# A change to a kernel

A Trainium2 kernel in raw Bass for eight cores. Each change is traced through the code before it is run; then its result is given, and at the end why.

## The inputs

From the reference program:

~~~python
D_MODEL = 1024
BATCH = 16
SEQ = 2048
DEPTH = 1
D_RNN = D_MODEL
H_R = 16
DH_R = D_RNN // H_R
RG_C = 8.0
CONV_W = 4
D_M = D_MODEL
H_M = 4
DH_M = D_M // H_M
CHUNK = 128
IN_SIZES = [D_RNN, D_RNN, D_M, D_M, D_M, H_M, H_M, D_MODEL, D_MODEL]
D_IN = sum(IN_SIZES)
EPS = 1e-6
def setup_inputs(seed: int = 0) -> dict:
    key = jax.random.key(seed)
    ks = jax.random.split(key, 24)
    L = DEPTH
    nrm = lambda k, shape, scale: jax.random.normal(k, shape, jnp.float32) * scale
    u = jax.random.uniform(ks[9], (L, D_RNN), jnp.float32, minval=0.9, maxval=0.999)
    s = u ** (1.0 / RG_C)
    rg_lambda = jnp.log(s) - jnp.log1p(-s)
    ml_b_f = jnp.broadcast_to(jnp.linspace(3.0, 6.0, H_M, dtype=jnp.float32), (L, H_M)) + nrm(ks[16], (L, H_M), 0.01)
    return {
        "x": nrm(ks[0], (BATCH, SEQ, D_MODEL), 1.0),
        "g_pre": 1.0 + nrm(ks[1], (L, D_MODEL), 0.05),
        "w_in": nrm(ks[2], (L, D_MODEL, D_IN), D_MODEL ** -0.5),
        "rg_conv_w": nrm(ks[3], (L, CONV_W, D_RNN), CONV_W ** -0.5),
        "rg_conv_b": nrm(ks[4], (L, D_RNN), 0.02),
        "rg_w_a": nrm(ks[5], (L, H_R, DH_R, DH_R), DH_R ** -0.5),
        "rg_b_a": nrm(ks[6], (L, D_RNN), 0.02),
        "rg_w_x": nrm(ks[7], (L, H_R, DH_R, DH_R), DH_R ** -0.5),
        "rg_b_x": nrm(ks[8], (L, D_RNN), 0.02),
        "rg_lambda": rg_lambda,
        "ml_conv_w": nrm(ks[10], (L, CONV_W, D_M), CONV_W ** -0.5),
        "ml_conv_b": nrm(ks[11], (L, D_M), 0.02),
        "ml_w_q": nrm(ks[12], (L, H_M, DH_M, DH_M), DH_M ** -0.5),
        "ml_w_k": nrm(ks[13], (L, H_M, DH_M, DH_M), DH_M ** -0.5),
        "ml_w_v": nrm(ks[14], (L, H_M, DH_M, DH_M), DH_M ** -0.5),
        "ml_b_i": nrm(ks[15], (L, H_M), 0.1),
        "ml_b_f": ml_b_f,
        "ml_norm_g": 1.0 + nrm(ks[17], (L, D_M), 0.05),
        "ml_skip": 1.0 + nrm(ks[18], (L, D_M), 0.05),
        "w_branch_r": nrm(ks[19], (L, D_RNN, D_MODEL), D_RNN ** -0.5),
        "w_branch_m": nrm(ks[20], (L, D_M, D_MODEL), D_M ** -0.5),
        "w_out": nrm(ks[21], (L, D_MODEL, D_MODEL), D_MODEL ** -0.5),
        "g_post": 1.0 + nrm(ks[22], (L, D_MODEL), 0.05),
    }
~~~

## The kernel

This version passes the check below. Parts that the changes do not touch are left out, as marked.

~~~python
import numpy as np
from contextlib import ExitStack
import concourse.bass as bass
import concourse.mybir as mybir
from concourse.bass_utils import run_bass_kernel_spmd
F32 = mybir.dt.float32
BF16 = mybir.dt.bfloat16
ALU = mybir.AluOpType
AF = mybir.ActivationFunctionType
D = 1024
KC = 8
T = 512
NSUB = 4
H = 4
EPS = 1e-6
NRING = 14
NYR = 12
NYM = 12
MATS = ("rx", "rz", "mx", "mz", "mo", "gr", "gm", "br", "bm", "wo")
PV_GPRE, PV_RCB, PV_RBA, PV_RBX, PV_LAM, PV_MCB, PV_MNG, PV_MSK = range(8)
PV_RCW = 8
PV_MCW = 12
NPV = 16
class Queue:
    def __init__(self, eng, ride):
        self.eng = eng
        self.ride = ride
        self.passed = {}
        self.held = None
    def wait_ge(self, sem, value):
        if value <= 0 or self.passed.get(sem.name, 0) >= value:
            return
        self.passed[sem.name] = value
        if self.held is not None:
            self.eng.wait_ge(*self.held)
        self.held = (sem, value)
        if not self.ride:
            self.stand()
    def stand(self):
        if self.held is not None:
            self.eng.wait_ge(*self.held)
            self.held = None
    def on(self, inst):
        if self.held is not None:
            inst._wait_ge(*self.held)
            self.held = None
        return inst
    def act(self, out, in_, func, **kw):
        if "accum_out" in kw:
            self.stand()
        return self.on(self.eng.activation(out, in_, func, **kw))
    def tt(self, out, a, b, op):
        return self.on(self.eng.tensor_tensor(out, a, b, op))
    def ts(self, out, a, s1, s2, op0, op1=None):
        if s2 is None:
            return self.on(self.eng.tensor_scalar(out, a, s1, None, op0))
        return self.on(self.eng.tensor_scalar(out, a, s1, s2, op0, op1))
    def stt(self, out, a, s, b, op0, op1):
        return self.on(self.eng.scalar_tensor_tensor(out, a, s, b, op0, op1))
    def scan(self, out, d0, d1, init, op0, op1):
        return self.on(self.eng.tensor_tensor_scan(out, d0, d1, init, op0, op1))
    def cp(self, out, in_):
        return self.on(self.eng.tensor_copy(out, in_))
    def memset(self, ap, val):
        return self.on(self.eng.memset(ap, val))
    def dma(self, out, in_, **kw):
        self.stand()
        return self.eng.dma_start(out=out, in_=in_, **kw)
def units_of(step, t, i, s):
    if step in ("MX", "MZ", "RX", "RZ"):
        return (step.lower(), 2 * i + s, 1)
    if step == "MO" and s == 0:
        return ("mo", 2 * i, 2)
    if step in ("GR", "GM", "BR", "BM"):
        return (step.lower(), i, 1)
    if step == "WO" and i % 2 == 0:
        return ("wo", 4 * s, 4)
    return None
# ... lines 79 to 111 left out
def period(t, h, prev, gaps):
# ... lines 113 to 123 left out
    if prev:
        yield ("RB", *prev, 0)
        yield ("RB", *prev, 1)
    yield ("CV", t, h, 0)
    yield ("CV", t, h, 1)
    if t == 0:
        yield ("QW", t, h, 0)
    if prev:
        yield ("ET", *prev, 0)
    yield ("MZ", t, h, 0)
    yield ("RC", t, h, 0)
    yield ("MZ", t, h, 1)
    yield ("RC", t, h, 1)
    yield ("SC", t, h, 0)
    yield from gaps[0]
    yield ("QK", t, h, 0)
    yield from gaps[1]
    yield ("QK", t, h, 1)
    yield ("DM", t, h, 0)
    if prev:
        yield ("RZ", *prev, 0)
        yield ("RY", *prev, 0)
        yield ("RZ", *prev, 1)
        yield ("RY", *prev, 1)
    yield ("RG", t, h, 0)
    yield from gaps[2]
    yield ("RG", t, h, 1)
    yield ("DR", t, h, 0)
    yield ("RA", t, h, 0)
    yield ("KB", t, h, 0)
    yield ("VV", t, h, 0)
    yield from gaps[3]
    yield ("MO", t, h, 0)
    yield ("KB", t, h, 1)
    yield ("VV", t, h, 1)
    yield from gaps[4]
# ... lines 160 to 169 left out
    yield from gaps[9]
def steps(NT):
    for s in range(NSUB):
        yield ("X1", 0, 0, s)
# ... lines 174 to 214 left out
def build(NSEQ, S):
    NTILE = S // T
    NT = NSEQ * NTILE
    STEPS = list(steps(NT))
    nc = bass.Bass("TRN2", target_bir_lowering=False)
    es = ExitStack()
    def dram(name, shape, dt, kind):
        return nc.dram_tensor(name, list(shape), dt, kind=kind).ap()
# ... lines 223 to 230 left out
    cid_d = dram("c_ident", [128, 128], F32, "ExternalInput")
    cmask_d = dram("c_mask", [128, 128], F32, "ExternalInput")
    out_d = dram("out", [NSEQ * S, D], F32, "ExternalOutput")
    wbf_d = dram("wbf", [40, 2, 128, KC, 128], BF16, "Internal")
    def sb(name, shape, dt=F32):
        return es.enter_context(nc.sbuf_tensor("s_" + name, list(shape), dt))
    ring = sb("ring", [128, NRING, KC, 128], BF16)
    xt = sb("xt", [128, 3, D])
    xs = sb("xs", [128, D], BF16)
    junk = sb("junk", [128, T], BF16)
    xnT = sb("xnT", [128, 3, KC, T], BF16)
    gpost_bc = sb("gpost_bc", [128, D])
    ident = sb("ident", [128, 128], BF16)
    ident32 = sb("ident32", [128, 128])
    maskT = sb("maskT", [128, 128])
    ones4 = sb("ones4", [4, 128])
    one1 = sb("one1", [4, 1])
    neghalf = sb("neghalf", [128, 4])
    eye4bc = sb("eye4bc", [4, 4, 4])
    pv = sb("pv", [128, NPV, 8])
# ... lines 251 to 253 left out
    hbx = sb("hbx", [128, 8])
    ptmp = sb("ptmp", [128, 8])
    bif = sb("bif", [4, 2])
    nbf = sb("nbf", [4, 1])
    wqk = sb("wqk", [128, 8, 256], BF16)
    wv = sb("wv", [128, 8, 256], BF16)
    wa = sb("wa", [128, 8, 128], BF16)
    wx = sb("wx", [128, 8, 128], BF16)
    wif = sb("wif", [128, 8, 36], BF16)
    dgR = sb("dgR", [128, 2, 4, 128], BF16)
    dgM = sb("dgM", [128, 2, 4, 128], BF16)
    rxb = sb("rxb", [128, 2, 3 + T], BF16)
    mxb = sb("mxb", [128, 2, 3 + T], BF16)
    hisR = sb("hisR", [128, KC, 3], BF16)
    hisM = sb("hisM", [128, KC, 3], BF16)
    ss = sb("ss", [128, 4])
    ms = sb("ms", [128, 4])
    rstd = sb("rstd", [128, 4])
    ubf = sb("ubf", [128, 2, T], BF16)
    u32 = sb("u32", [128, 2, T])
    tr = sb("tr", [128, 2, T])
    ti = sb("ti", [128, 2, T])
    a_t = sb("a_t", [128, 2, T])
# ... lines 277 to 317 left out
    ps = es.enter_context(nc.psum_tensor("ps", [128, 8, 512], F32))
    def bank(b):
        return ps[:, b, :]
    def bank_bf(b):
        return ps[:, b, :].bitcast(BF16)
    def sem(name):
        return es.enter_context(nc.semaphore(name))
    ld_const, ld_wif, ld_wa, ld_wx, ld_wq, ld_wk, ld_wv = [
        sem(n) for n in ("ld_const", "ld_wif", "ld_wa", "ld_wx", "ld_wq", "ld_wk", "ld_wv")]
    ld_ring = [sem("ld_ring%d" % i) for i in range(NRING)]
    st_ring = [sem("st_ring%d" % i) for i in range(NRING)]
    ld_cast = [sem("ld_cast%d" % i) for i in range(NRING)]
    ld_gpost = sem("ld_gpost")
    ld_x = [sem("ld_x0"), sem("ld_x1"), sem("ld_x2"), sem("ld_x3")]
    ld_res = [sem("ld_res0"), sem("ld_res1")]
    st_out = [sem("st_out0"), sem("st_out1")]
    pe_xT, pe_if, pe_gt, pe_rx, pe_ru, pe_rg, pe_rz = [
        sem(n) for n in ("pe_xT", "pe_if", "pe_gt", "pe_rx", "pe_ru", "pe_rg", "pe_rz")]
    pe_mx, pe_mc, pe_mz, pe_q, pe_qw, pe_kb, pe_vv, pe_mo = [
        sem(n) for n in ("pe_mx", "pe_mc", "pe_mz", "pe_q", "pe_qw", "pe_kb", "pe_vv", "pe_mo")]
    pe_dc, pe_p, pe_hT, pe_gr, pe_br, pe_gm, pe_bm, pe_wo = [
        sem(n) for n in ("pe_dc", "pe_p", "pe_hT", "pe_gr", "pe_br", "pe_gm", "pe_bm", "pe_wo")]
    a_pt, a_ss, a_xs, a_lf, a_ex, a_u, a_ti, a_a, a_sq, a_tz = [
        sem(n) for n in ("a_pt", "a_ss", "a_xs", "a_lf", "a_ex", "a_u", "a_ti", "a_a", "a_sq", "a_tz")]
    a_c, a_cb, a_mz, a_q, a_v, a_to, a_C, a_hn, a_tf, a_ss2 = [
        sem(n) for n in ("a_c", "a_cb", "a_mz", "a_q", "a_v", "a_to", "a_C", "a_hn", "a_tf", "a_ss2")]
    v_set, v_ms, v_xnT, v_gst, v_g, v_gx, v_rh, v_wt, v_rxb, v_u, v_b, v_hs, v_hh, v_yr = [
        sem(n) for n in ("v_set", "v_ms", "v_xnT", "v_gst", "v_g", "v_gx", "v_rh", "v_wt", "v_rxb", "v_u", "v_b",
                         "v_hs", "v_hh", "v_yr")]
    v_mxb, v_qw, v_kb, v_wn, v_sm, v_C, v_hm, v_den, v_bn, v_mv, v_ep, v_nm, v_t1, v_ym = [
        sem(n) for n in ("v_mxb", "v_qw", "v_kb", "v_wn", "v_sm", "v_C", "v_hm", "v_den", "v_bn", "v_mv", "v_ep", "v_nm",
                         "v_t1", "v_ym")]
    v_y1, v_y2, v_yT, v_m2, v_ob = [sem(n) for n in ("v_y1", "v_y2", "v_yT", "v_m2", "v_ob")]
    p_set, p_rstd, p_dgR, p_hoR, p_hiR, p_dgM, p_hoM, p_hiM, p_c0, p_h0, p_scm, p_rs, p_rs2, p_out = [
        sem(n) for n in ("p_set", "p_rstd", "p_dgR", "p_hoR", "p_hiR", "p_dgM", "p_hoM", "p_hiM", "p_c0", "p_h0",
                         "p_scm", "p_rs", "p_rs2", "p_out")]
    ROUND = (0, 1, 2, 3, 6)
    BANK_L = (4, 7)
    BANK_DC = 5
    groups = []
    for st, t, i, s in STEPS:
        g = 4 * t + i
        n = 2 * g + s
        if st == "X3":
# ... lines 362 to 377 left out
        elif st == "KB":
            groups.append((("kb", n), [(v_kb, n + 1)]))
        elif st == "VV":
            groups.append((("vv", n), [(a_v, 2 * n + 2)]))
        elif st == "MO":
            groups.append((("mo", n), [(a_to, n + 1)]))
        elif st == "ET":
            groups.append((("hT", g), [(v_t1, 2 * g + 2)]))
        elif st == "RX":
            groups.append((("rx", n), [(v_rxb, n + 1)]))
        elif st == "RC":
            groups.append((("ru", n), [(a_u, 2 * n + 2)]))
        elif st == "RG":
            groups.append((("ra", n), [(a_ti, 2 * n + 1)]))
            groups.append((("ri", n), [(a_ti, 2 * n + 2)]))
        elif st == "RZ":
            groups.append((("rz", n), [(v_hh, n + 1)]))
        elif st == "GR":
            groups.append((("gr", t, i), [(a_tf, 16 * t + 2 * i + 1)]))
        elif st == "GM":
            groups.append((("gm", t, i), [(a_tf, 16 * t + 2 * i + 2)]))
# ... lines 399 to 404 left out
    BANK = {key: ROUND[k % 5] for k, (key, _) in enumerate(groups)}
    EMPTIED = {key: (groups[k - 5][1] if k >= 5 else []) for k, (key, _) in enumerate(groups)}
    def used_up(st, t, i, s):
        g = 4 * t + i
        n = 2 * g + s
        return {"MX": (pe_mx, n + 1), "MZ": (pe_mz, n + 1), "RX": (pe_rx, n + 1), "RZ": (pe_rz, n + 1),
                "MO": (pe_mo, 2 * g + 2), "GR": (pe_gr, 8 * t + i + 1), "GM": (pe_gm, 8 * t + i + 1),
                "BR": (pe_br, 8 * t + i + 1), "BM": (pe_bm, 8 * t + i + 1),
                "WO": (pe_wo, 8 * t + 2 * (i + 1) + s + 1)}[st]
    LAST_STEP = {(st, t, i, s): x for x, (st, t, i, s) in enumerate(STEPS)}
    SLOT, LOADED, LOADS_AT, STORES_AT, STORED, STORE_STEP = {}, {}, {}, {}, {}, {}
# ... lines 416 to 420 left out
    for x, (st, t, i, s) in enumerate(STEPS):
# ... lines 422 to 457 left out
    def slot_of(st, t, i, s):
        if st == "MO":
            s = 0
        elif st == "WO":
            i -= i % 2
        return SLOT[st, t, i, s]
    def loaded(st, t, i, s):
        if st == "MO":
            s = 0
        elif st == "WO":
            i -= i % 2
        return LOADED[st, t, i, s]
    def dsc(t, h, s):
        return dlt[:, t % 2, s * 4 + h:s * 4 + h + 1]
    def x_rows(k):
        if k < 4:
            return (xt[:, k, :] if k < 3 else obuf[:]), ld_x[k], 16
        return xt[:, 0, :], ld_x[0], 16 * (k - 2)
    def yr_slot(t, c):
        return (KC * t + c) % NYR
    def ym_slot(t, c):
        return (KC * t + c) % NYM
    def tensor_program(eng):
        q = Queue(eng, True)
        def mm(out, lhsT, rhs, start, stop):
            return q.on(eng.matmul(out, lhsT, rhs, start=start, stop=stop))
        def empty_bank(*key):
            for sem_, value in EMPTIED[key]:
                q.wait_ge(sem_, value)
            return bank(BANK[key])
        def proj(out, st, t, i, s, rhs):
            q.wait_ge(*loaded(st, t, i, s))
            w = ring[:, slot_of(st, t, i, s)]
            for k in range(KC):
                inst = mm(out, w[:, k, :], rhs(k), k == 0, k == KC - 1)
            return inst
        for st, t, i, s in STEPS:
# ... lines 495 to 498 left out
            def xn(k, t=t):
                return xnT[:, t % 3, k, :]
# ... lines 501 to 611 left out
                b = bank_bf(BANK["hT", g])
                for s2 in range(NSUB):
                    q.wait_ge(a_hn, 4 * g + s2 + 1)
                    for e in range(2):
                        inst = q.on(eng.transpose(b[:, e * 512 + s2 * 128:e * 512 + (s2 + 1) * 128],
                                                  hn[:, s2, e * 128:(e + 1) * 128], ident[:]))
                inst.then_inc(pe_hT, 1)
            elif st == "RX":
                proj(empty_bank("rx", n), st, t, i, s, xn).then_inc(pe_rx, 1)
            elif st == "RC":
                b = empty_bank("ru", n)
                q.wait_ge(v_rxb, n + 1)
                q.wait_ge(p_hiR, n + 1)
                q.wait_ge(p_dgR, n + 1)
                for jj in range(4):
                    inst = mm(b, dgR[:, s, jj, :], rxb[:, s, jj:jj + T], jj == 0, jj == 3)
                inst.then_inc(pe_ru, 1)
            elif st == "RG":
                q.wait_ge(ld_wa, 16)
                q.wait_ge(ld_wx, 16)
                q.wait_ge(a_u, 2 * n + 2)
                c = 2 * i + s
                mm(empty_bank("ra", n), wa[:, c, :], ubf[:, s, :], True, True).then_inc(pe_rg, 1)
                mm(empty_bank("ri", n), wx[:, c, :], ubf[:, s, :], True, True).then_inc(pe_rg, 1)
            elif st == "RZ":
                proj(empty_bank("rz", n), st, t, i, s, xn).then_inc(pe_rz, 1)
            elif st == "GR":
                proj(empty_bank("gr", t, i), st, t, i, s, xn).then_inc(pe_gr, 1)
            elif st == "GM":
                proj(empty_bank("gm", t, i), st, t, i, s, xn).then_inc(pe_gm, 1)
            elif st == "BR":
                q.wait_ge(v_yr, 8 * t + 8)
                proj(empty_bank("br", t, i), st, t, i, s, lambda k, t=t: yrT[:, yr_slot(t, k), :]).then_inc(pe_br, 1)
            elif st == "BM":
                q.wait_ge(v_ym, 8 * t + 8)
                proj(empty_bank("bm", t, i), st, t, i, s, lambda k, t=t: ymT[:, ym_slot(t, k), :]).then_inc(pe_bm, 1)
            elif st == "WO":
                q.wait_ge(v_yT, 8 * t + 8)
# ... lines 650 to 655 left out
    def scalar_program(eng):
        q = Queue(eng, True)
        q.wait_ge(ld_const, 64)
        q.act(ptmp[:], pv[:, PV_LAM, :], AF.Exp, scale=-1.0).then_inc(a_pt, 1)
        q.wait_ge(a_pt, 1)
        q.act(ptmp[:], ptmp[:], AF.Ln, bias=1.0).then_inc(a_pt, 1)
        for st, t, i, s in STEPS:
            g = 4 * t + i
# ... lines 664 to 666 left out
            if st == "X1":
                k = 4 * t + s
                xin, ld, value = x_rows(k)
                q.wait_ge(ld, value)
                q.wait_ge(v_ms, k - 3)
                q.wait_ge(a_ss, k)
                q.wait_ge(pe_xT, k)
# ... lines 674 to 699 left out
            elif st == "MZ":
                q.wait_ge(pe_mz, n + 1)
                q.wait_ge(v_ym, n - 1)
                q.act(szm[:, s, :], bank(BANK["mz", n]), AF.Silu).then_inc(a_mz, 1)
            elif st == "QK":
                q.wait_ge(pe_q, n + 1)
                q.act(qT[:, s, :], bank(BANK["q", n]), AF.Copy).then_inc(a_q, 1)
            elif st == "VV":
                q.wait_ge(pe_vv, n + 1)
                q.wait_ge(v_wt, 2 * t + 2)
                q.wait_ge(p_set, 2)
                for s2 in (2 * s, 2 * s + 1):
                    o = (s2 % 2) * 256
# ... lines 713 to 719 left out
            elif st == "LC":
                par = s % 2
                hc = i if par == 0 else H
                if s == 0 and t % NTILE == 0:
                    q.wait_ge(p_c0, 4 * (t // NTILE) + i + 1)
                elif s == 0:
                    q.wait_ge(v_C, 2 * (4 * (g - 4) + 4))
                else:
                    q.wait_ge(v_C, 2 * ns)
                q.wait_ge(pe_p, ns - 1)
                q.wait_ge(v_wt, 2 * t + 2)
                q.act(Cbf[:, par, :, 0:257], Cst[:, hc, :, 0:257], AF.Copy, scale=dsc(t, i, s)).then_inc(a_C, 1)
            elif st == "EH":
                q.wait_ge(v_nm, g + 1)
                q.wait_ge(pe_hT, g)
                for s2 in range(NSUB):
                    q.act(hn[:, s2, :], to_[:, s2, :], AF.Identity, bias=nmr[:, s2:s2 + 1],
                          scale=rs4[:, s2:s2 + 1]).then_inc(a_hn, 1)
            elif st == "RC":
                q.wait_ge(pe_ru, n + 1)
                q.wait_ge(pe_rg, 2 * (n - 1))
                q.act(ubf[:, s, :], bank(BANK["ru", n]), AF.Identity, bias=pv[:, PV_RCB, c:c + 1]).then_inc(a_u, 1)
                q.wait_ge(v_b, n - 1)
                q.act(u32[:, s, :], bank(BANK["ru", n]), AF.Identity, bias=pv[:, PV_RCB, c:c + 1]).then_inc(a_u, 1)
            elif st == "RG":
                q.wait_ge(pe_rg, 2 * n + 1)
                q.act(tr[:, s, :], bank(BANK["ra", n]), AF.Tanh, bias=hba[:, c:c + 1], scale=0.5).then_inc(a_ti, 1)
                q.wait_ge(pe_rg, 2 * n + 2)
                q.wait_ge(v_u, n - 1)
                q.act(ti[:, s, :], bank(BANK["ri", n]), AF.Tanh, bias=hbx[:, c:c + 1], scale=0.5).then_inc(a_ti, 1)
            elif st == "RA":
                for p in range(2):
                    m = 2 * g + p
                    cp = 2 * i + p
                    q.wait_ge(a_ti, 2 * m + 1)
                    q.wait_ge(v_hs, 2 * m - 3)
                    q.act(a_t[:, p, :], tr[:, p, :], AF.Exp, bias=cvh[:, cp:cp + 1], scale=cvh[:, cp:cp + 1]).then_inc(a_a, 1)
                    q.act(a2s[:, p, :], tr[:, p, :], AF.Exp, bias=cv1[:, cp:cp + 1], scale=cv1[:, cp:cp + 1]).then_inc(a_a, 1)
            elif st == "RS":
                for p in range(2):
                    q.wait_ge(a_a, 2 * (2 * g + p) + 2)
                    q.act(a2s[:, p, :], a2s[:, p, :], AF.Sqrt, bias=1.0, scale=-1.0).then_inc(a_sq, 1)
            elif st == "RZ":
                q.wait_ge(pe_rz, n + 1)
                q.wait_ge(v_yr, n - 1)
                q.act(tz[:, s, :], bank(BANK["rz", n]), AF.Tanh, scale=0.5).then_inc(a_tz, 1)
            elif st == "GR":
                q.wait_ge(pe_gr, 8 * t + i + 1)
                q.wait_ge(pe_gt, 2 * (t + 1) + 2 if t + 1 < NT else 0)
                q.wait_ge(v_y1, 8 * t + i)
                q.act(trm[:, 0, :], bank(BANK["gr", t, i]), AF.Tanh, scale=0.5).then_inc(a_tf, 1)
            elif st == "GM":
                q.wait_ge(pe_gm, 8 * t + i + 1)
                q.wait_ge(v_yT, 8 * t + i)
                q.act(trm[:, 1, :], bank(BANK["gm", t, i]), AF.Tanh, scale=0.5).then_inc(a_tf, 1)
            elif st == "WO":
                m = 8 * t + 2 * i + s
                q.wait_ge(pe_wo, m + 1)
                q.wait_ge(v_m2, 2 * (4 * t + i - 1))
                q.wait_ge(a_ss2, m)
                q.act(junk[:], bank(BANK["wo", t, i, s]), AF.Square,
                      accum_out=ss2[:, i % 2, s:s + 1]).then_inc(a_ss2, 1)
    def vector_program(eng):
        q = Queue(eng, True)
        q.wait_ge(ld_const, 64)
        q.cp(ident[:], ident32[:]).then_inc(v_set, 1)
        for c in range(4):
            inst = q.cp(eye4bc[:, c, :], ident32[0:4, 0:4])
        inst.then_inc(v_set, 1)
        q.wait_ge(a_pt, 2)
        q.ts(cv1[:], ptmp[:], -8.0, None, ALU.mult).then_inc(v_set, 1)
        q.ts(cvh[:], ptmp[:], -4.0, None, ALU.mult).then_inc(v_set, 1)
        q.ts(hba[:], pv[:, PV_RBA, :], 0.5, None, ALU.mult).then_inc(v_set, 1)
        q.ts(hbx[:], pv[:, PV_RBX, :], 0.5, None, ALU.mult).then_inc(v_set, 1)
        q.ts(nbf[:], bif[:, 1:2], -1.0, None, ALU.mult).then_inc(v_set, 1)
        for st, t, i, s in STEPS:
            g = 4 * t + i
# ... lines 797 to 800 left out
            if st == "X1":
                q.wait_ge(a_ss, 4 * t + s + 1)
                q.wait_ge(p_rstd, 4 * t + s - 3)
                q.ts(ms[:, s:s + 1], ss[:, s:s + 1], 1.0 / D, EPS, ALU.mult, ALU.add).then_inc(v_ms, 1)
            elif st == "X3":
                q.wait_ge(pe_xT, 4 * t + s + 1)
                q.wait_ge(pe_gm, 8 * (t - 2))
                q.tt(xnT[:, t % 3, :, s * 128:(s + 1) * 128], bank_bf(BANK["xT", t, s]).rearrange("p (k t) -> p k t", k=KC),
                     pv[:, PV_GPRE, :].unsqueeze(2).to_broadcast([128, KC, 128]), ALU.mult).then_inc(v_xnT, 1)
            elif st == "GB" and i == 0:
                if tl == 0:
                    q.wait_ge(v_g, 8 * t)
                    q.memset(Bc[:], 0.0).then_inc(v_gst, 1)
                    q.memset(Gext[:, 0:1], 0.0).then_inc(v_gx, 1)
                else:
                    q.wait_ge(v_g, 8 * t)
                    q.cp(Gext[:, 0:1], Gext[:, 4:5]).then_inc(v_gx, 1)
                q.wait_ge(a_lf, 2 * t + 2)
                q.wait_ge(p_set, 2)
                q.wait_ge(v_gst, seq + 1)
                q.wait_ge(v_yT, 8 * t - 8)
                q.scan(g_B, one1[:, 0:1].to_broadcast([4, T]), g_lf, Bc[:, 0:1], ALU.mult, ALU.subtract).then_inc(v_g, 1)
                q.wait_ge(v_g, 8 * t + 1)
                q.cp(Bc[:], g_B[:, T - 1:T]).then_inc(v_g, 1)
                q.wait_ge(pe_if, t + 1)
                q.stt(g_A, bank(BANK["gi", t])[0:4, :], bif[:, 0:1], g_B, ALU.add, ALU.subtract).then_inc(v_g, 1)
            elif st == "GB" and i == 1:
                q.wait_ge(v_g, 8 * t + 3)
                q.wait_ge(v_gx, t + 1)
                q.scan(g_lf, g_A, g_A, Gext[:, 0:1], ALU.max, ALU.max).then_inc(v_g, 1)
                q.wait_ge(v_g, 8 * t + 4)
                q.cp(Gext[:, 1:5].unsqueeze(2), g_lf.rearrange("p (c t) -> p c t", t=128)[:, :, 127:128]).then_inc(v_g, 1)
            elif st == "GB":
                q.wait_ge(v_g, 8 * t + 5)
                q.wait_ge(a_ex, 3 * t)
                q.tt(dl0[:], Gext[:, 0:4], Gext[:, 1:5], ALU.subtract).then_inc(v_g, 1)
                Rb = Gext[:, 1:5].unsqueeze(2).to_broadcast([4, 4, 128])
                q.tt(g_A.rearrange("p (c t) -> p c t", t=128), g_A.rearrange("p (c t) -> p c t", t=128), Rb,
                     ALU.subtract).then_inc(v_g, 1)
                q.tt(g_B.rearrange("p (c t) -> p c t", t=128), g_B.rearrange("p (c t) -> p c t", t=128), Rb,
                     ALU.add).then_inc(v_g, 1)
            elif st == "GD":
                q.wait_ge(a_ex, 3 * t + 1)
                q.wait_ge(v_set, 2)
                q.wait_ge(pe_gt, 2 * t)
                q.tt(rhsd[:], dl[:].unsqueeze(2).to_broadcast([4, 4, 4]), eye4bc[:], ALU.mult).then_inc(v_rh, 1)
            elif st == "GE":
                b = bank(BANK["gt", t])
                q.wait_ge(pe_gt, 2 * t + 2)
                q.wait_ge(a_C, 16 * (t - 1))
                q.wait_ge(a_v, 16 * (t - 1))
                q.wait_ge(v_den, 32 * (t - 1))
                q.cp(wtok[:, t % 2].rearrange("p c j -> p (c j)"), b[:, 0:32]).then_inc(v_wt, 1)
                q.cp(dlt[:, t % 2, :], b[:, 32:48]).then_inc(v_wt, 1)
            elif st == "MX":
                q.wait_ge(pe_mx, n + 1)
                q.wait_ge(p_hoM, n - 1)
                q.cp(mxb[:, s, 3:3 + T], bank(BANK["mx", n])).then_inc(v_mxb, 1)
            elif st == "RX":
                q.wait_ge(pe_rx, n + 1)
                q.wait_ge(p_hoR, n - 1)
                q.cp(rxb[:, s, 3:3 + T], bank(BANK["rx", n])).then_inc(v_rxb, 1)
            elif st == "QW":
                for e in range(2):
                    q.wait_ge(pe_qw, 2 * g + e + 1)
                    q.ts(wqk[:, 2 * i + e, :], bank(BANK["qw", 2 * g + e])[:, 0:256], 1.0 / 16.0, None,
                         ALU.mult).then_inc(v_qw, 1)
            elif st == "KB":
                q.wait_ge(pe_kb, n + 1)
                q.cp(kb[:, 2 * s:2 * s + 2, :].rearrange("p a b -> p (a b)"), bank_bf(BANK["kb", n])[:, 0:512]).then_inc(v_kb, 1)
                if s == 0:
                    q.wait_ge(v_wt, 2 * t + 2)
                    q.wait_ge(pe_p, 4 * g)
                    q.wait_ge(p_set, 2)
                    q.cp(wva[:, :, 256], wtok[:, t % 2, :, i]).then_inc(v_wn, 1)
            elif st == "L0":
                b = bank(BANK_L[s % 2])
                hc, hn_ = (i, H) if s % 2 == 0 else (H, i)
                q.wait_ge(pe_dc, ns + 1)
                q.wait_ge(pe_p, ns - 1)
                q.tt(smT[:, s % 2, :], b[:, 0:128], maskT[:], ALU.mult).then_inc(v_sm, 1)
                q.wait_ge(v_C, 2 * ns)
                q.wait_ge(a_C, ns)
                if s == 0 and tl == 0:
                    q.wait_ge(p_c0, 4 * seq + i + 1)
                q.wait_ge(v_wt, 2 * t + 2)
                q.stt(Cst[:, hn_, :, 256], Cst[:, hc, :, 256], dsc(t, i, s),
                      b[:, 400:404].rearrange("p (k t) -> p k t", t=2)[:, :, 0], ALU.mult, ALU.add).then_inc(v_C, 1)
                q.stt(Cst[:, hn_, :, 0:256], Cst[:, hc, :, 0:256], dsc(t, i, s),
                      bank(BANK_DC).rearrange("p (k e) -> p k e", k=2), ALU.mult, ALU.add).then_inc(v_C, 1)
            elif st == "L2":
                Pv = bank(BANK_L[s % 2])[:, 128:385]
                q.wait_ge(pe_p, ns + 1)
                q.wait_ge(a_to, 2 * g + s // 2 + 1)
                q.stt(to_[:, s, :], to_[:, s, :], 1.0, Pv[:, 0:256], ALU.add, ALU.mult).then_inc(v_hm, 1)
                q.ts(den[:, s:s + 1], Pv[:, 256:257], -1.0, wtok[:, t % 2, s, 4 + i:5 + i], ALU.mult, ALU.max).then_inc(v_den, 1)
                q.wait_ge(v_den, 2 * ns + 1)
                q.tt(den[:, s:s + 1], den[:, s:s + 1], Pv[:, 256:257], ALU.max).then_inc(v_den, 1)
                q.wait_ge(v_hm, ns + 1)
                q.on(eng.bn_stats(stats[:, s, :], to_[:, s, :])).then_inc(v_bn, 1)
                q.wait_ge(v_bn, ns + 1)
                q.on(eng.bn_aggr(mv[:, s, :], stats[:, s, :])).then_inc(v_mv, 1)
            elif st == "E0":
                q.wait_ge(v_den, 8 * g + 8)
                q.wait_ge(p_rs, g)
                q.tt(epsv[:], den[:], den[:], ALU.mult).then_inc(v_ep, 1)
                q.wait_ge(v_ep, 2 * g + 1)
                q.wait_ge(v_mv, 4 * g + 4)
                q.stt(epsv[:], epsv[:], 4.0 * EPS, mv[:, :, 1], ALU.mult, ALU.add).then_inc(v_ep, 1)
            elif st == "E1":
                q.wait_ge(p_rs, g + 1)
                q.wait_ge(a_hn, 4 * g)
                q.stt(nmr[:], mv[:, :, 0], -1.0, rs4[:], ALU.mult, ALU.mult).then_inc(v_nm, 1)
            elif st == "ET":
                b = bank_bf(BANK["hT", g])
                for e in range(2):
                    m = 2 * g + e
                    ce = 2 * i + e
                    q.wait_ge(pe_hT, g + 1)
                    q.wait_ge(p_scm, m + 1)
                    q.stt(scm[:, e, :], b[:, e * 512:(e + 1) * 512], pv[:, PV_MNG, ce:ce + 1], scm[:, e, :],
                          ALU.mult, ALU.add).then_inc(v_t1, 1)
                    q.wait_ge(v_t1, m + 1)
                    q.wait_ge(a_mz, m + 1)
                    q.wait_ge(pe_bm, 8 * ((8 * t + ce - NYM) // 8) + 8)
                    q.tt(ymT[:, ym_slot(t, ce), :], scm[:, e, :], szm[:, e, :], ALU.mult).then_inc(v_ym, 1)
            elif st == "RA":
                for p in range(2):
                    m = 2 * g + p
                    q.wait_ge(a_ti, 2 * m + 2)
                    q.wait_ge(a_u, 2 * m + 2)
                    q.stt(u32[:, p, :], ti[:, p, :], 1.0, u32[:, p, :], ALU.add, ALU.mult).then_inc(v_u, 1)
            elif st == "RB":
                q.wait_ge(a_sq, n + 1)
                q.wait_ge(v_u, n + 1)
                q.tt(a2s[:, s, :], a2s[:, s, :], u32[:, s, :], ALU.mult).then_inc(v_b, 1)
                q.wait_ge(v_b, n + 1)
                q.wait_ge(a_a, 2 * n + 2)
                if tl == 0:
                    q.wait_ge(p_h0, seq + 1)
                else:
                    q.wait_ge(v_hs, 2 * (n - 7))
                q.wait_ge(v_yr, n - 1)
                q.scan(hh[:, s, :], a_t[:, s, :], a2s[:, s, :], hst[:, c:c + 1], ALU.mult, ALU.add).then_inc(v_hs, 1)
                q.wait_ge(v_hs, 2 * n + 1)
                q.cp(hst[:, c:c + 1], hh[:, s, T - 1:T]).then_inc(v_hs, 1)
            elif st == "RY":
                q.wait_ge(a_tz, n + 1)
                q.wait_ge(v_hs, 2 * n + 2)
                q.stt(hh[:, s, :], bank(BANK["rz", n]), 0.25, hh[:, s, :], ALU.mult, ALU.mult).then_inc(v_hh, 1)
                q.wait_ge(v_hh, n + 1)
                q.wait_ge(pe_br, 8 * ((8 * t + c - NYR) // 8) + 8)
                q.stt(yrT[:, yr_slot(t, c), :], tz[:, s, :], 1.0, hh[:, s, :], ALU.add, ALU.mult).then_inc(v_yr, 1)
            elif st == "BR":
                m = 8 * t + i
                q.wait_ge(pe_br, m + 1)
                q.wait_ge(a_tf, 16 * t + 2 * i + 1)
                q.wait_ge(v_yT, m)
                q.stt(y1[:], trm[:, 0, :], 1.0, bank(BANK["br", t, i]), ALU.add, ALU.mult).then_inc(v_y1, 1)
            elif st == "BM":
                m = 8 * t + i
                q.wait_ge(pe_bm, m + 1)
                q.wait_ge(a_tf, 16 * t + 2 * i + 2)
                q.stt(trm[:, 1, :], trm[:, 1, :], 1.0, bank(BANK["bm", t, i]), ALU.add, ALU.mult).then_inc(v_y2, 1)
                q.wait_ge(v_y1, m + 1)
                q.wait_ge(v_y2, m + 1)
                q.wait_ge(pe_wo, 8 * t)
                q.tt(yT[:, i, :], y1[:], trm[:, 1, :], ALU.add).then_inc(v_yT, 1)
            elif st == "WM":
                k = 4 * t + i
# ... lines 971 to 985 left out
    def gpsimd_program(eng):
        q = Queue(eng, True)
        def first_weights(st, t, i, s, waits):
            kind, c, w = units_of(st, t, i, s)
            for sem_, value in waits:
                q.wait_ge(sem_, value)
            slot = SLOT[st, t, i, s]
            for k in range(w):
                pair, half = divmod(c + k, 2)
                q.dma(ring[:, slot + k], wbig_d[4 * MATS.index(kind) + pair, half],
                      max_dma_last_dim=4096).then_inc(ld_cast[slot], 16)
        q.memset(wif[:], 0.0).then_inc(p_set, 1)
        q.wait_ge(p_set, 1)
        q.dma(wif[:, :, 0:4], wif_d[:, :, 0:4]).then_inc(ld_wif, 16)
        q.dma(wif[:, :, 32:36], wif_d[:, :, 4:8]).then_inc(ld_wif, 16)
        q.memset(ones4[:], 1.0)
        q.memset(one1[:], 1.0)
        q.memset(neghalf[:], -0.5)
        q.memset(hst[:], 0.0).then_inc(p_h0, 1)
        q.memset(wva[:], 0.0).then_inc(p_set, 1)
        q.wait_ge(ld_x[1], 16)
        small = {3: (wqT, wqkv_d[0], ld_wq), 5: (wkT, wqkv_d[1], ld_wk), 6: (wv[:], wqkv_d[2], ld_wv),
                 7: (wa[:], wgate_d[0], ld_wa), 8: (wx[:], wgate_d[1], ld_wx)}
        for k, ld in enumerate(LOADS_AT[-1, True]):
            first_weights(*ld)
            if k in small:
                dst, src, s_ld = small[k]
                q.dma(dst, src, max_dma_last_dim=4096).then_inc(s_ld, 16)
        q.wait_ge(p_set, 2)
        for x, (st, t, i, s) in enumerate(STEPS):
            g = 4 * t + i
            seq, tl = divmod(t, NTILE)
            for ld in LOADS_AT.get((x, True), []):
                first_weights(*ld)
            if st == "X1":
                k = 4 * t + s
                q.wait_ge(v_ms, k + 1)
                q.wait_ge(a_xs, k - 3)
                q.tt(rstd[:, s:s + 1], ms[:, s:s + 1], neghalf[:, 0:1], ALU.pow).then_inc(p_rstd, 1)
            elif st in ("DM", "DR"):
                buf, hist, dg, row0 = (mxb, hisM, dgM, PV_MCW) if st == "DM" else (rxb, hisR, dgR, PV_RCW)
                v_in, pec, p_ho, p_hi, p_dg = ((v_mxb, pe_mc, p_hoM, p_hiM, p_dgM) if st == "DM" else
                                               (v_rxb, pe_ru, p_hoR, p_hiR, p_dgR))
                if g >= 0:
                    for e in range(2):
                        q.wait_ge(v_in, 2 * g + e + 1)
                        q.cp(hist[:, 2 * i + e, :], buf[:, e, T:T + 3]).then_inc(p_ho, 1)
                gn = g + 1
                if gn == 4 * NT:
                    continue
                q.wait_ge(ld_const, 64)
                for e in range(2):
                    q.wait_ge(pec, 2 * gn + e - 1)
                    if (gn // 4) % NTILE == 0:
                        q.memset(buf[:, e, 0:3], 0.0).then_inc(p_hi, 1)
                    else:
                        q.wait_ge(p_ho, 2 * (gn - 4) + e + 1)
                        q.cp(buf[:, e, 0:3], hist[:, 2 * (gn % 4) + e, :]).then_inc(p_hi, 1)
                q.wait_ge(v_set, 1)
                for e in range(2):
                    for jj in range(4):
                        inst = q.ts(dg[:, e, jj, :], ident[:], pv[:, row0 + jj, 2 * (gn % 4) + e:2 * (gn % 4) + e + 1],
                                    0.0, ALU.mult, ALU.add)
                    inst.then_inc(p_dg, 1)
                if st == "DM" and (gn // 4) % NTILE == 0:
                    q.wait_ge(v_C, 2 * (4 * (gn - 4) + 4))
                    q.wait_ge(a_C, 4 * (gn - 4) + 4)
                    q.memset(Cst[:, gn % 4, :, :], 0.0).then_inc(p_c0, 1)
            elif st == "SC":
                for e in range(2):
                    m = 2 * g + e
                    ce = 2 * i + e
                    q.wait_ge(a_c, m + 1)
                    q.wait_ge(v_ym, m - 1)
                    q.ts(scm[:, e, :], c32[:, e, :], pv[:, PV_MSK, ce:ce + 1], 0.0, ALU.mult, ALU.add).then_inc(p_scm, 1)
            elif st == "E0":
                q.wait_ge(v_ep, 2 * g + 2)
                q.wait_ge(v_nm, g)
                q.wait_ge(a_hn, 4 * g)
                q.tt(rs4[:], epsv[:], neghalf[:], ALU.pow).then_inc(p_rs, 1)
            elif st == "RY" and i == 3 and s == 1 and tl == NTILE - 1 and t < NT - 1:
                q.wait_ge(v_hs, 2 * (2 * g + s) + 2)
                q.memset(hst[:], 0.0).then_inc(p_h0, 1)
            elif st == "WM":
                k = 4 * t + i
                osl = i % 2
                q.wait_ge(v_m2, 2 * k + 2)
                q.wait_ge(v_ob, 2 * k - 2)
                q.tt(rs2[:, osl:osl + 1], ms2[:, osl:osl + 1], neghalf[:, 0:1], ALU.pow).then_inc(p_rs2, 1)
            elif st == "WY":
                k = 4 * t + i
                q.wait_ge(v_ob, 2 * k + 2)
                q.wait_ge(ld_res[k % 2], 16 * (k // 2 + 1))
                q.tt(xt[:, 1 + k % 2, :], obuf[:], xt[:, 1 + k % 2, :], ALU.add).then_inc(p_out, 1)
    def sync_program(eng):
        q = Queue(eng, False)
        def rows(t, s):
            seq, tl = divmod(t, NTILE)
            r0 = seq * S + tl * T + s * 128
            return slice(r0, r0 + 128)
        def weights(st, t, i, s, waits):
            kind, c, w = units_of(st, t, i, s)
            for sem_, value in waits:
                q.wait_ge(sem_, value)
            slot = SLOT[st, t, i, s]
            for k in range(w):
                pair, half = divmod(c + k, 2)
                q.dma(ring[:, slot + k], wbf_d[4 * MATS.index(kind) + pair, half]).then_inc(ld_ring[slot], 16)
        def keep_weights(st, t, i, s):
            kind, c, w = units_of(st, t, i, s)
            slot = SLOT[st, t, i, s]
            q.wait_ge(*LOADED[st, t, i, s])
            for k in range(w):
                pair, half = divmod(c + k, 2)
                q.dma(wbf_d[4 * MATS.index(kind) + pair, half], ring[:, slot + k]).then_inc(st_ring[slot + k], 16)
        def input_rows(k):
            if k < 4 * NT:
                if k >= 4:
                    q.wait_ge(a_xs, k)
                xin, ld, value = x_rows(k)
                q.dma(xin, x_d[rows(k // 4, k % 4), :]).then_inc(ld, 16)
        def residual_rows(k):
            if k < 4 * NT:
                q.wait_ge(a_xs, 4)
                q.wait_ge(st_out[k % 2], 16 * (k // 2))
                q.dma(xt[:, 1 + k % 2, :], x_d[rows(k // 4, k % 4), :]).then_inc(ld_res[k % 2], 16)
        def store_rows(k):
            q.wait_ge(p_out, k + 1)
            q.dma(out_d[rows(k // 4, k % 4), :], xt[:, 1 + k % 2, :]).then_inc(st_out[k % 2], 16)
        store_at, reload_at = {}, {}
        for x, (st, t, i, s) in enumerate(STEPS):
# ... lines 1117 to 1125 left out
        for x, (st, t, i, s) in enumerate(STEPS):
# ... lines 1127 to 1147 left out
    def _(e):
        tensor_program(e)
    @block.scalar
    def _(e):
        scalar_program(e)
    @block.vector
    def _(e):
        vector_program(e)
    @block.gpsimd
    def _(e):
        gpsimd_program(e)
    @block.sync
    def _(e):
        sync_program(e)
    es.close()
    return nc
def prep_weights(inp):
# ... lines 1165 to 1179 left out
    for n in ("ml_w_q", "ml_w_k", "ml_w_v"):
        W = np.asarray(inp[n][0], f)
        if n != "ml_w_v":
            W = W.transpose(0, 2, 1)
# ... lines 1184 to 1186 left out
    for n in ("rg_w_a", "rg_w_x"):
        W = np.asarray(inp[n][0], f)
        G = np.zeros((128, 8, 128), f)
# ... lines 1190 to 1206 left out
_NC_CACHE = {}
def kernel(**inputs):
    x = np.asarray(inputs["x"], np.float32)
    B, S, _ = x.shape
# ... lines 1211 to 1226 left out
~~~

## The check

Each version is built for the chip and then run in the instruction-level simulator with its race detector on. The run must end, and the outputs must be finite and agree with the reference within bounds. A version can fail by a data race, a semaphore race, a deadlock, NaN or inf, wrong values, a read of memory that it has not written, or a refusal by the build. The simulator fills memory that was never written with NaN and refuses most reads of bytes that still belong to an earlier tile.

## Change 1, to the kernel above

~~~diff
--- before.py
+++ after.py
@@ -130,10 +130,10 @@
         yield ("QW", t, h, 0)
     if prev:
         yield ("ET", *prev, 0)
+    yield ("RC", t, h, 0)
     yield ("MZ", t, h, 0)
-    yield ("RC", t, h, 0)
+    yield ("RC", t, h, 1)
     yield ("MZ", t, h, 1)
-    yield ("RC", t, h, 1)
     yield ("SC", t, h, 0)
     yield from gaps[0]
     yield ("QK", t, h, 0)
@@ -145,8 +145,10 @@
         yield ("RY", *prev, 0)
         yield ("RZ", *prev, 1)
         yield ("RY", *prev, 1)
+    yield ("RU", t, h, 0)
     yield ("RG", t, h, 0)
     yield from gaps[2]
+    yield ("RU", t, h, 1)
     yield ("RG", t, h, 1)
     yield ("DR", t, h, 0)
     yield ("RA", t, h, 0)
@@ -260,11 +262,10 @@
     wa = sb("wa", [128, 8, 128], BF16)
     wx = sb("wx", [128, 8, 128], BF16)
     wif = sb("wif", [128, 8, 36], BF16)
-    dgR = sb("dgR", [128, 2, 4, 128], BF16)
     dgM = sb("dgM", [128, 2, 4, 128], BF16)
-    rxb = sb("rxb", [128, 2, 3 + T], BF16)
+    rx32 = sb("rx32", [128, 2, 3 + T])
     mxb = sb("mxb", [128, 2, 3 + T], BF16)
-    hisR = sb("hisR", [128, KC, 3], BF16)
+    hisR = sb("hisR", [128, KC, 3])
     hisM = sb("hisM", [128, KC, 3], BF16)
     ss = sb("ss", [128, 4])
     ms = sb("ms", [128, 4])
@@ -331,8 +332,8 @@
     ld_x = [sem("ld_x0"), sem("ld_x1"), sem("ld_x2"), sem("ld_x3")]
     ld_res = [sem("ld_res0"), sem("ld_res1")]
     st_out = [sem("st_out0"), sem("st_out1")]
-    pe_xT, pe_if, pe_gt, pe_rx, pe_ru, pe_rg, pe_rz = [
-        sem(n) for n in ("pe_xT", "pe_if", "pe_gt", "pe_rx", "pe_ru", "pe_rg", "pe_rz")]
+    pe_xT, pe_if, pe_gt, pe_rx, pe_rg, pe_rz = [
+        sem(n) for n in ("pe_xT", "pe_if", "pe_gt", "pe_rx", "pe_rg", "pe_rz")]
     pe_mx, pe_mc, pe_mz, pe_q, pe_qw, pe_kb, pe_vv, pe_mo = [
         sem(n) for n in ("pe_mx", "pe_mc", "pe_mz", "pe_q", "pe_qw", "pe_kb", "pe_vv", "pe_mo")]
     pe_dc, pe_p, pe_hT, pe_gr, pe_br, pe_gm, pe_bm, pe_wo = [
@@ -341,15 +342,15 @@
         sem(n) for n in ("a_pt", "a_ss", "a_xs", "a_lf", "a_ex", "a_u", "a_ti", "a_a", "a_sq", "a_tz")]
     a_c, a_cb, a_mz, a_q, a_v, a_to, a_C, a_hn, a_tf, a_ss2 = [
         sem(n) for n in ("a_c", "a_cb", "a_mz", "a_q", "a_v", "a_to", "a_C", "a_hn", "a_tf", "a_ss2")]
-    v_set, v_ms, v_xnT, v_gst, v_g, v_gx, v_rh, v_wt, v_rxb, v_u, v_b, v_hs, v_hh, v_yr = [
-        sem(n) for n in ("v_set", "v_ms", "v_xnT", "v_gst", "v_g", "v_gx", "v_rh", "v_wt", "v_rxb", "v_u", "v_b",
+    v_set, v_ms, v_xnT, v_gst, v_g, v_gx, v_rh, v_wt, v_rx, v_u, v_b, v_hs, v_hh, v_yr = [
+        sem(n) for n in ("v_set", "v_ms", "v_xnT", "v_gst", "v_g", "v_gx", "v_rh", "v_wt", "v_rx", "v_u", "v_b",
                          "v_hs", "v_hh", "v_yr")]
     v_mxb, v_qw, v_kb, v_wn, v_sm, v_C, v_hm, v_den, v_bn, v_mv, v_ep, v_nm, v_t1, v_ym = [
         sem(n) for n in ("v_mxb", "v_qw", "v_kb", "v_wn", "v_sm", "v_C", "v_hm", "v_den", "v_bn", "v_mv", "v_ep", "v_nm",
                          "v_t1", "v_ym")]
     v_y1, v_y2, v_yT, v_m2, v_ob = [sem(n) for n in ("v_y1", "v_y2", "v_yT", "v_m2", "v_ob")]
-    p_set, p_rstd, p_dgR, p_hoR, p_hiR, p_dgM, p_hoM, p_hiM, p_c0, p_h0, p_scm, p_rs, p_rs2, p_out = [
-        sem(n) for n in ("p_set", "p_rstd", "p_dgR", "p_hoR", "p_hiR", "p_dgM", "p_hoM", "p_hiM", "p_c0", "p_h0",
+    p_set, p_rstd, p_u, p_hoR, p_hiR, p_dgM, p_hoM, p_hiM, p_c0, p_h0, p_scm, p_rs, p_rs2, p_out = [
+        sem(n) for n in ("p_set", "p_rstd", "p_u", "p_hoR", "p_hiR", "p_dgM", "p_hoM", "p_hiM", "p_c0", "p_h0",
                          "p_scm", "p_rs", "p_rs2", "p_out")]
     ROUND = (0, 1, 2, 3, 6)
     BANK_L = (4, 7)
@@ -384,9 +385,7 @@
         elif st == "ET":
             groups.append((("hT", g), [(v_t1, 2 * g + 2)]))
         elif st == "RX":
-            groups.append((("rx", n), [(v_rxb, n + 1)]))
-        elif st == "RC":
-            groups.append((("ru", n), [(a_u, 2 * n + 2)]))
+            groups.append((("rx", n), [(v_rx, n + 1)]))
         elif st == "RG":
             groups.append((("ra", n), [(a_ti, 2 * n + 1)]))
             groups.append((("ri", n), [(a_ti, 2 * n + 2)]))
@@ -618,18 +617,10 @@
                 inst.then_inc(pe_hT, 1)
             elif st == "RX":
                 proj(empty_bank("rx", n), st, t, i, s, xn).then_inc(pe_rx, 1)
-            elif st == "RC":
-                b = empty_bank("ru", n)
-                q.wait_ge(v_rxb, n + 1)
-                q.wait_ge(p_hiR, n + 1)
-                q.wait_ge(p_dgR, n + 1)
-                for jj in range(4):
-                    inst = mm(b, dgR[:, s, jj, :], rxb[:, s, jj:jj + T], jj == 0, jj == 3)
-                inst.then_inc(pe_ru, 1)
             elif st == "RG":
                 q.wait_ge(ld_wa, 16)
                 q.wait_ge(ld_wx, 16)
-                q.wait_ge(a_u, 2 * n + 2)
+                q.wait_ge(a_u, n + 1)
                 c = 2 * i + s
                 mm(empty_bank("ra", n), wa[:, c, :], ubf[:, s, :], True, True).then_inc(pe_rg, 1)
                 mm(empty_bank("ri", n), wx[:, c, :], ubf[:, s, :], True, True).then_inc(pe_rg, 1)
@@ -735,12 +726,10 @@
                 for s2 in range(NSUB):
                     q.act(hn[:, s2, :], to_[:, s2, :], AF.Identity, bias=nmr[:, s2:s2 + 1],
                           scale=rs4[:, s2:s2 + 1]).then_inc(a_hn, 1)
-            elif st == "RC":
-                q.wait_ge(pe_ru, n + 1)
+            elif st == "RU":
+                q.wait_ge(p_u, 4 * n + 4)
                 q.wait_ge(pe_rg, 2 * (n - 1))
-                q.act(ubf[:, s, :], bank(BANK["ru", n]), AF.Identity, bias=pv[:, PV_RCB, c:c + 1]).then_inc(a_u, 1)
-                q.wait_ge(v_b, n - 1)
-                q.act(u32[:, s, :], bank(BANK["ru", n]), AF.Identity, bias=pv[:, PV_RCB, c:c + 1]).then_inc(a_u, 1)
+                q.act(ubf[:, s, :], u32[:, s, :], AF.Copy).then_inc(a_u, 1)
             elif st == "RG":
                 q.wait_ge(pe_rg, 2 * n + 1)
                 q.act(tr[:, s, :], bank(BANK["ra", n]), AF.Tanh, bias=hba[:, c:c + 1], scale=0.5).then_inc(a_ti, 1)
@@ -858,8 +847,9 @@
                 q.cp(mxb[:, s, 3:3 + T], bank(BANK["mx", n])).then_inc(v_mxb, 1)
             elif st == "RX":
                 q.wait_ge(pe_rx, n + 1)
+                q.wait_ge(p_u, 4 * (n - 2) + 4)
                 q.wait_ge(p_hoR, n - 1)
-                q.cp(rxb[:, s, 3:3 + T], bank(BANK["rx", n])).then_inc(v_rxb, 1)
+                q.cp(rx32[:, s, 3:3 + T], bank(BANK["rx", n])).then_inc(v_rx, 1)
             elif st == "QW":
                 for e in range(2):
                     q.wait_ge(pe_qw, 2 * g + e + 1)
@@ -928,7 +918,7 @@
                 for p in range(2):
                     m = 2 * g + p
                     q.wait_ge(a_ti, 2 * m + 2)
-                    q.wait_ge(a_u, 2 * m + 2)
+                    q.wait_ge(a_u, m + 1)
                     q.stt(u32[:, p, :], ti[:, p, :], 1.0, u32[:, p, :], ALU.add, ALU.mult).then_inc(v_u, 1)
             elif st == "RB":
                 q.wait_ge(a_sq, n + 1)
@@ -1023,9 +1013,8 @@
                 q.wait_ge(a_xs, k - 3)
                 q.tt(rstd[:, s:s + 1], ms[:, s:s + 1], neghalf[:, 0:1], ALU.pow).then_inc(p_rstd, 1)
             elif st in ("DM", "DR"):
-                buf, hist, dg, row0 = (mxb, hisM, dgM, PV_MCW) if st == "DM" else (rxb, hisR, dgR, PV_RCW)
-                v_in, pec, p_ho, p_hi, p_dg = ((v_mxb, pe_mc, p_hoM, p_hiM, p_dgM) if st == "DM" else
-                                               (v_rxb, pe_ru, p_hoR, p_hiR, p_dgR))
+                buf, hist = (mxb, hisM) if st == "DM" else (rx32, hisR)
+                v_in, p_ho, p_hi = (v_mxb, p_hoM, p_hiM) if st == "DM" else (v_rx, p_hoR, p_hiR)
                 if g >= 0:
                     for e in range(2):
                         q.wait_ge(v_in, 2 * g + e + 1)
@@ -1035,22 +1024,38 @@
                     continue
                 q.wait_ge(ld_const, 64)
                 for e in range(2):
-                    q.wait_ge(pec, 2 * gn + e - 1)
+                    if st == "DM":
+                        q.wait_ge(pe_mc, 2 * gn + e - 1)
+                    else:
+                        q.wait_ge(p_u, 4 * (2 * gn + e - 1))
                     if (gn // 4) % NTILE == 0:
                         q.memset(buf[:, e, 0:3], 0.0).then_inc(p_hi, 1)
                     else:
                         q.wait_ge(p_ho, 2 * (gn - 4) + e + 1)
                         q.cp(buf[:, e, 0:3], hist[:, 2 * (gn % 4) + e, :]).then_inc(p_hi, 1)
-                q.wait_ge(v_set, 1)
-                for e in range(2):
-                    for jj in range(4):
-                        inst = q.ts(dg[:, e, jj, :], ident[:], pv[:, row0 + jj, 2 * (gn % 4) + e:2 * (gn % 4) + e + 1],
-                                    0.0, ALU.mult, ALU.add)
-                    inst.then_inc(p_dg, 1)
+                if st == "DM":
+                    q.wait_ge(v_set, 1)
+                    for e in range(2):
+                        for jj in range(4):
+                            inst = q.ts(dgM[:, e, jj, :], ident[:],
+                                        pv[:, PV_MCW + jj, 2 * (gn % 4) + e:2 * (gn % 4) + e + 1], 0.0, ALU.mult, ALU.add)
+                        inst.then_inc(p_dgM, 1)
                 if st == "DM" and (gn // 4) % NTILE == 0:
                     q.wait_ge(v_C, 2 * (4 * (gn - 4) + 4))
                     q.wait_ge(a_C, 4 * (gn - 4) + 4)
                     q.memset(Cst[:, gn % 4, :, :], 0.0).then_inc(p_c0, 1)
+            elif st == "RC":
+                n = 2 * g + s
+                c = 2 * i + s
+                q.wait_ge(v_rx, n + 1)
+                q.wait_ge(p_hiR, n + 1)
+                q.wait_ge(v_b, n - 1)
+                q.ts(u32[:, s, :], rx32[:, s, 3:3 + T], pv[:, PV_RCW + 3, c:c + 1], pv[:, PV_RCB, c:c + 1],
+                     ALU.mult, ALU.add).then_inc(p_u, 1)
+                for jj in range(3):
+                    q.wait_ge(p_u, 4 * n + 1 + jj)
+                    q.stt(u32[:, s, :], rx32[:, s, jj:jj + T], pv[:, PV_RCW + jj, c:c + 1], u32[:, s, :],
+                          ALU.mult, ALU.add).then_inc(p_u, 1)
             elif st == "SC":
                 for e in range(2):
                     m = 2 * g + e
~~~

### Trace

1. Hunks in order.
 - `period`: RC moves ahead of each MZ; new RU steps precede RG 0 and RG 1.
 - Buffers: `dgR` leaves, `rxb` (BF16) becomes `rx32` (F32), `hisR` becomes F32.
 - Semaphores: `pe_ru` leaves, `v_rxb` becomes `v_rx`, `p_dgR` becomes `p_u`.
 - `groups`: the "ru" entry leaves; "rx" is released by `v_rx`.
 - Tensor: the RC branch leaves; RG waits `a_u` at n+1.
 - Scalar: RC becomes RU, one copy of `u32` into `ubf`.
 - Vector: RX writes `rx32` with a new `p_u` wait; RA waits `a_u` at m+1.
 - GpSimd: DM/DR lose the dgR work; a new RC branch writes `u32` with one tensor_scalar and three scalar_tensor_tensor.

2. Arithmetic of the new convolution. The matmul form summed `dgR[jj]` times `rxb[:, s, jj:jj+T]` for jj 0..3, then added PV_RCB. The new form starts with tap 3 on columns 3..514 plus the bias, then adds taps 0, 1, 2 on columns jj..jj+511. Width 3+512 = 515 holds them all. The taps and bias match, now in fp32, and the bias enters once because RU uses plain `AF.Copy`.

3. Count of `p_u`. Per n there are four increments, all by GpSimd. For n=0, the waits for jj=0,1,2 are 1, 2, 3 and the final value is 4; RU waits 4n+4 = 4. For n=5 the first instruction brings 21, the waits are 21, 22, 23, and the end is 24. Only one queue increments it, so no other engine can satisfy a wait early. The Trainium skill warns that consecutive Pool instructions are not a barrier between Q7 cores; here each dependent step waits on its producer's semaphore, and the partitions are the same ones on each core anyway.

4. Is `u32` overwritten too early? RC for n waits `v_b` at n-1, met when RB of n-2, the last user of that half, has multiplied `a2s` by `u32`. RB waited `v_u`, RA's in-place write waited `a_u` at m+1, and that increment is RU's read. For n=2, `v_b` 1 means RB of n=0. For n=0 and 1 the values -1 and 0 are skipped. This wait used to sit on the scalar engine; it moved with the write.

5. `rx32`, main columns. RX of n waits `p_u` at 4(n-2)+4, all four reads of n-2, and `p_hoR` at n-1, the history copy of n-2. At n=2 that is 4 and 1. The old order came through PE's queue and `pe_rx`; without a PE reader the explicit wait replaces it. In the other direction RC waits `v_rx` n+1.

6. `rx32`, the three head columns. DR for gn=1, e=0 waits `p_u` 4(2+0-1) = 4, so conv n=0 has finished; e=1 waits 8, conv n=1. For gn=0 the values are -4 and 0, skipped, with nothing earlier to protect. Either the memset or the copy from `hisR` increments `p_hiR`, and RC waits it at n+1. History copies are now F32 to F32, with `p_ho` at 2(gn-4)+e+1 as before.

7. `ubf` and the consumers of `a_u`. RU increments once per n, so the values are n+1. RU waits `pe_rg` 2(n-1): for n=2, 2 means both gate matmuls of n=0 have read. PE's RG waits n+1 and RA m+1. No printed place still expects 2n+2, and "ru", the only release on `a_u`, is gone.

8. Removed PE waits: `v_rxb`, `p_hiR`, `p_dgR`. The first two reappear on GpSimd; the third's buffer no longer exists. Did DM lose anything? `dgM` keeps `v_set` 1, its loop and `p_dgM`; the `pe_mc` wait stays under DM. The `ld_const` wait stands ahead of the buffer heads, so `pv` is loaded before RC, since RC needs `p_hiR` from a DR that follows that wait.

9. PSUM banks. Two groups per period fall out of the rotation, so every bank number shifts. `BANK` and `EMPTIED` are both built from the same list, and group k waits the release of k-5 in the new list. With entries removed that predecessor lies no later in step order than before. Lines 362-377 and 399-404 are left out, so their releases are not readable; the printed ones are self-consistent.

10. Deadlock. RC n on GpSimd needs RX n, DR of g-1 and RB of n-2. RB of the previous period is yielded ahead of CV, before RC. RC 0 moves only across MZ 0, and RC 1 stays just before the place of MZ 1, so no RX lies between. RU 0 follows RC 0 and precedes RG 0; RU 1 precedes RG 1. SC behind RC waits `a_c` from CV and `v_ym`, neither needing a later GpSimd step. First-weight loads issue on the same queue; their placement (lines 416-457) and `gap_steps` are left out. The printed waits all point backward.

11. Legality of the added instructions. The tensor_scalar has two pointer scalars, both from `pv`, F32, which meets the same-dtype demand. All operands are SBUF, so GpSimd touches no PSUM. Is `scalar_tensor_tensor` accepted on GpSimd? The printed kernel uses it only on the vector engine; GpSimd runs tensor_tensor and tensor_scalar with a pointer. The Trainium skill does not say either way for this opcode, so it remains a real uncertainty rather than a finding. Output and in1 are the identical access pattern, so the in-place form has no shifted overlap. RU's input is fp32 SBUF and its output bf16 SBUF, ordinary for ACTIVATE.

12. Names and space. The replaced name lists keep equal lengths on both sides, and no printed line still names `dgR`, `rxb`, `pe_ru`, `p_dgR` or `v_rxb`. Bytes per partition: `dgR` frees 2048, `rx32` adds 4120-2060 = 2060, `hisR` adds 48; the net is +60. The total cannot be formed from the printed lines, but growth is tiny.

13. Weighing. No ordering fault, count mismatch or wrong tap has appeared. The riskiest new access is GpSimd overwriting `u32`, closed by `q.wait_ge(v_b, n - 1)`; next is RX over `rx32`, closed by `q.wait_ge(p_u, 4 * (n - 2) + 4)`. The remaining doubt is a build refusal of `scalar_tensor_tensor` on GpSimd. The forecast is that the version should pass.

Verdict before the run: it passes the check (chance of passing: 70 in 100).

### Result

The version was refused by the build.

~~~text
ValueError: I-15468: Engine Pool is invalid for TensorScalarPtr instruction. Must be DVE. A scalar_tensor_tensor runs only on the Vector engine (DVE), and the compiler refuses the program. Use nc.vector.scalar_tensor_tensor
  line 1161, in build: @block.gpsimd
  line 1163, in _: gpsimd_program(e)
  line 1057, in gpsimd_program: q.stt(u32[:, s, :], rx32[:, s, jj:jj + T], pv[:, PV_RCW + jj, c:c + 1], u32[:, s, :],
  line 59, in stt: return self.on(self.eng.scalar_tensor_tensor(out, a, s, b, op0, op1))
~~~

## Trying a fix

Step 11 named this fault: `q.stt` in `gpsimd_program` at line 1057 emits TensorScalarPtr on Pool, and the build refuses that instruction, I-15468. A Pool repair needs each tap split into `tensor_scalar` and `tensor_tensor`; `tr[:, s, :]`, idle between `RA` and `RG`, can hold the product, guarded by semaphores.

~~~diff
--- before.py
+++ after.py
@@ -353,4 +353,5 @@
         sem(n) for n in ("p_set", "p_rstd", "p_u", "p_hoR", "p_hiR", "p_dgM", "p_hoM", "p_hiM", "p_c0", "p_h0",
                          "p_scm", "p_rs", "p_rs2", "p_out")]
+    p_w = sem("p_w")
     ROUND = (0, 1, 2, 3, 6)
     BANK_L = (4, 7)
@@ -1055,6 +1056,8 @@
                 for jj in range(3):
                     q.wait_ge(p_u, 4 * n + 1 + jj)
-                    q.stt(u32[:, s, :], rx32[:, s, jj:jj + T], pv[:, PV_RCW + jj, c:c + 1], u32[:, s, :],
-                          ALU.mult, ALU.add).then_inc(p_u, 1)
+                    q.ts(tr[:, s, :], rx32[:, s, jj:jj + T], pv[:, PV_RCW + jj, c:c + 1], 0.0,
+                         ALU.mult, ALU.add).then_inc(p_w, 1)
+                    q.wait_ge(p_w, 3 * n + 1 + jj)
+                    q.tt(u32[:, s, :], u32[:, s, :], tr[:, s, :], ALU.add).then_inc(p_u, 1)
             elif st == "SC":
                 for e in range(2):
~~~

Both opcodes already run on Pool. `p_w` gains three per n, and `p_u` keeps four. `v_b` at n-1 follows `a_sq`, hence both reads of `tr` for n-2; scalar `RG` overwrites `tr` only after `RU` waited for `p_u` 4n+4. No buffer is added. The risks are a likely absent use of `tr` in a left-out line and a fault in the new step order that the refusal hid; a pass is more likely. Chance of passing: 77 in 100.

The patched version passed the check.

The run confirms that Pool takes the split taps and that `tr[:, s, :]` serves as their scratch with `p_w` and the old `p_u` totals; it was not made on a chip. The patch cures the fault. The convolution stays on GpSimd, but the single instruction of each of taps 0, 1 and 2 becomes two, and `tr` must now stay free during `RC`. That no left-out line uses `tr` then was a guess, which the pass supports. The other printed `q.stt` calls are in `vector_program`.

## Why change 1 failed

The rule that decides the case is that `scalar_tensor_tensor` runs only on the Vector engine; it comes from the build's message. The opening `q.ts` with two `pv` scalars is legal on Pool, since the patched version keeps it. Before the change the convolution ran as matmuls on the tensor engine, and each printed `q.stt` was issued by the vector engine, so Pool never met the opcode.

On a chip. The build refuses this version, so no program exists and nothing reaches a chip.

The trace in hindsight. Step 11 asked the right question, "Is `scalar_tensor_tensor` accepted on GpSimd?", and left it as "a real uncertainty rather than a finding". Steps 2 and 3 had already counted on those instructions running. The printed code gave a strong hint, though no proof: every printed `q.stt` of the passing kernel stands in `vector_program`, while its printed GpSimd compute uses only `cp`, `memset`, `ts` and `tt`. The shared `Queue` class offers `stt` to any engine and checks nothing, so it is no evidence of legality.

Two wordings are also false. Step 10 says "RC 1 stays just before the place of MZ 1", but RC 1 moved ahead of MZ 1; its conclusion that no RX lies between still holds. Step 9 says "every bank number shifts"; groups before the first removed entry keep theirs, and with `k % 5` five removals bring a number back. The numbers in steps 3 to 7 and 12 recount correctly, and the patched version keeps the four `p_u` increments per n.

To carry over. When a change moves work to GpSimd, check each opcode against that engine and not only its operands and waits: `scalar_tensor_tensor` is refused on Pool, while the patch's `tensor_scalar` with a pointer scalar (`ALU.mult`, `ALU.add`) and `tensor_tensor` (`ALU.add`) are accepted there. A helper method shared by all engines does not show that an engine has the instruction.
